# Double-buffering the half-swap staging of the rotary step in the heads block

A Trainium2 kernel in raw Bass, reviewed for correctness before it was run.

## The reference

~~~python
import jax
import jax.numpy as jnp
from jax import lax
import numpy as np
D_MODEL = 1024
BATCH = 1
SEQ = 1024
DEPTH = 1
HEAD_DIM = 64
N_HEADS = D_MODEL // HEAD_DIM
N_HEADS_SB = N_HEADS // 2
N_HEADS_DIL = N_HEADS - N_HEADS_SB
D_SB = N_HEADS_SB * HEAD_DIM
D_DIL = N_HEADS_DIL * HEAD_DIM
D_IN = 3 * D_SB + 3 * D_DIL
D_FF = 2816
DILATED_PATTERNS = ((128, 1), (512, 4), (2048, 16))
BLOCK = 128
ROPE_THETA = 10000.0
RMS_EPS = 1e-6
HALF_STEP = 0.5
kernel_name = 'hybrid_stickbreak_dilated_macaron'
def rmsnorm(x, gain):
    xf = x.astype(jnp.float32)
    y = xf * lax.rsqrt(jnp.mean(xf * xf, axis=-1, keepdims=True) + RMS_EPS)
    return (y * gain.astype(jnp.float32)).astype(x.dtype)
def swiglu(x, w_gate, w_up, w_down):
    return (jax.nn.silu(x @ w_gate) * (x @ w_up)) @ w_down
def rotary(t, positions):
    half = t.shape[-1] // 2
    inv_freq = ROPE_THETA ** (-jnp.arange(half, dtype=jnp.float32) / half)
    ang = positions.astype(jnp.float32)[:, None] * inv_freq[None, :]
    cos, sin = jnp.cos(ang), jnp.sin(ang)
    tf = t.astype(jnp.float32)
    t1, t2 = tf[..., :half], tf[..., half:]
    return jnp.concatenate([t1 * cos - t2 * sin, t2 * cos + t1 * sin], axis=-1).astype(t.dtype)
def split_heads(t, n_heads):
    b, s, _ = t.shape
    return t.reshape(b, s, n_heads, HEAD_DIM).transpose(0, 2, 1, 3)
def merge_heads(t):
    b, h, s, d = t.shape
    return t.transpose(0, 2, 1, 3).reshape(b, s, h * d)
def stick_breaking_attention(q, k, v):
    b, h, s, d = q.shape
    nb = s // BLOCK
    scale = d ** -0.5
    qb = q.reshape(b, h, nb, BLOCK, d).transpose(2, 0, 1, 3, 4)
    key_pos = jnp.arange(s)
    def one_block(args):
        q_blk, blk = args
        q_pos = blk * BLOCK + jnp.arange(BLOCK)
        z = jnp.einsum('bhqd,bhkd->bhqk', q_blk, k, preferred_element_type=jnp.float32) * scale
        mask = key_pos[None, :] < q_pos[:, None]
        log_beta = jax.nn.log_sigmoid(z)
        log_stay = jnp.where(mask, jax.nn.log_sigmoid(-z), 0.0)
        later = lax.cumsum(log_stay, axis=3, reverse=True) - log_stay
        weights = jnp.where(mask, jnp.exp(log_beta + later), 0.0)
        return jnp.einsum('bhqk,bhkd->bhqd', weights.astype(v.dtype), v)
    out = lax.map(one_block, (qb, jnp.arange(nb)))
    return out.transpose(1, 2, 0, 3, 4).reshape(b, h, s, d)
def _dilated_pattern(q, k, v, window, dilation):
    b, h, s, d = q.shape
    span = window // dilation
    n_comp = s // dilation
    nb = n_comp // BLOCK
    def to_blocks(t):
        t = t.reshape(b, h, n_comp, dilation, d).transpose(0, 1, 3, 2, 4)
        return t.reshape(b, h, dilation, nb, BLOCK, d)
    def with_previous(t):
        prev = jnp.pad(t, ((0, 0), (0, 0), (0, 0), (1, 0), (0, 0), (0, 0)))[:, :, :, :-1]
        return jnp.concatenate([prev, t], axis=4)
    qb = to_blocks(q)
    kb = with_previous(to_blocks(k))
    vb = with_previous(to_blocks(v))
    z = jnp.einsum('bhcnqd,bhcnkd->bhcnqk', qb, kb, preferred_element_type=jnp.float32) * (d ** -0.5)
    q_idx = jnp.arange(BLOCK)[:, None] + BLOCK
    k_idx = jnp.arange(2 * BLOCK)[None, :]
    dist = q_idx - k_idx
    band = (dist >= 0) & (dist <= span)
    has_prev = (jnp.arange(nb) > 0)[:, None, None] | (k_idx >= BLOCK)[None]
    valid = band[None] & has_prev
    z = jnp.where(valid, z, -jnp.inf)
    m = jnp.max(z, axis=-1, keepdims=True)
    p = jnp.exp(z - m)
    denom = jnp.sum(p, axis=-1, keepdims=True)
    o = jnp.einsum('bhcnqk,bhcnkd->bhcnqd', p, vb.astype(jnp.float32)) / denom
    lse = m + jnp.log(denom)
    def from_blocks(t):
        e = t.shape[-1]
        t = t.reshape(b, h, dilation, n_comp, e).transpose(0, 1, 3, 2, 4)
        return t.reshape(b, h, s, e)
    return from_blocks(o), from_blocks(lse)
def dilated_mixture_attention(q, k, v):
    s = q.shape[2]
    outs, lses = [], []
    for window, dilation in DILATED_PATTERNS:
        unit = BLOCK * dilation
        s_pad = -(-s // unit) * unit
        pad = ((0, 0), (0, 0), (0, s_pad - s), (0, 0))
        o, lse = _dilated_pattern(jnp.pad(q, pad), jnp.pad(k, pad), jnp.pad(v, pad), window, dilation)
        outs.append(o[:, :, :s])
        lses.append(lse[:, :, :s])
    alpha = jax.nn.softmax(jnp.stack(lses), axis=0)
    return jnp.sum(alpha * jnp.stack(outs), axis=0).astype(q.dtype)
def token_mixer(h, w_in, sb_out_norm, dil_out_norm, w_out):
    seq = h.shape[1]
    proj = h @ w_in
    cuts = [D_SB, 2 * D_SB, 3 * D_SB, 3 * D_SB + D_DIL, 3 * D_SB + 2 * D_DIL]
    q_sb, k_sb, v_sb, q_dl, k_dl, v_dl = jnp.split(proj, cuts, axis=-1)
    positions = jnp.arange(seq)
    o_sb = stick_breaking_attention(split_heads(q_sb, N_HEADS_SB), split_heads(k_sb, N_HEADS_SB),
                                    split_heads(v_sb, N_HEADS_SB))
    o_dl = dilated_mixture_attention(rotary(split_heads(q_dl, N_HEADS_DIL), positions),
                                     rotary(split_heads(k_dl, N_HEADS_DIL), positions),
                                     split_heads(v_dl, N_HEADS_DIL))
    merged = jnp.concatenate([rmsnorm(merge_heads(o_sb), sb_out_norm),
                              rmsnorm(merge_heads(o_dl), dil_out_norm)], axis=-1)
    return merged @ w_out
def setup_inputs(seed: int = 0) -> dict:
    key = jax.random.key(seed)
    ks = jax.random.split(key, 16)
    def normal(k, shape, scale):
        return jax.random.normal(k, shape, jnp.float32) * scale
    def gain(k, shape):
        return 1.0 + 0.02 * jax.random.normal(k, shape, jnp.float32)
    dm, df = D_MODEL ** -0.5, D_FF ** -0.5
    return {
        'x': normal(ks[0], (BATCH, SEQ, D_MODEL), 1.0),
        'ffn1_norm': gain(ks[1], (DEPTH, D_MODEL)),
        'ffn1_w_gate': normal(ks[2], (DEPTH, D_MODEL, D_FF), dm),
        'ffn1_w_up': normal(ks[3], (DEPTH, D_MODEL, D_FF), dm),
        'ffn1_w_down': normal(ks[4], (DEPTH, D_FF, D_MODEL), df),
        'mix_norm': gain(ks[5], (DEPTH, D_MODEL)),
        'w_in': normal(ks[6], (DEPTH, D_MODEL, D_IN), dm),
        'sb_out_norm': gain(ks[7], (DEPTH, D_SB)),
        'dil_out_norm': gain(ks[8], (DEPTH, D_DIL)),
        'w_out': normal(ks[9], (DEPTH, D_MODEL, D_MODEL), dm),
        'ffn2_norm': gain(ks[10], (DEPTH, D_MODEL)),
        'ffn2_w_gate': normal(ks[11], (DEPTH, D_MODEL, D_FF), dm),
        'ffn2_w_up': normal(ks[12], (DEPTH, D_MODEL, D_FF), dm),
        'ffn2_w_down': normal(ks[13], (DEPTH, D_FF, D_MODEL), df),
        'final_norm': gain(ks[14], (D_MODEL,)),
    }
def reference(x, ffn1_norm, ffn1_w_gate, ffn1_w_up, ffn1_w_down, mix_norm, w_in, sb_out_norm,
              dil_out_norm, w_out, ffn2_norm, ffn2_w_gate, ffn2_w_up, ffn2_w_down, final_norm):
    for layer in range(DEPTH):
        x = x + HALF_STEP * swiglu(rmsnorm(x, ffn1_norm[layer]), ffn1_w_gate[layer],
                                   ffn1_w_up[layer], ffn1_w_down[layer])
        x = x + token_mixer(rmsnorm(x, mix_norm[layer]), w_in[layer], sb_out_norm[layer],
                            dil_out_norm[layer], w_out[layer])
        x = x + HALF_STEP * swiglu(rmsnorm(x, ffn2_norm[layer]), ffn2_w_gate[layer],
                                   ffn2_w_up[layer], ffn2_w_down[layer])
    return rmsnorm(x, final_norm)
_drawn_inputs = setup_inputs
def setup_inputs(seed=0):
    import zlib
    import numpy as np
    out = dict(_drawn_inputs(seed))
    spreads = {}
    factors = {'ffn1_norm': 5.052,
     'sb_out_norm': 5.703,
     'dil_out_norm': 5.956,
     'ffn2_norm': 8.0,
     'final_norm': 2.873}
    for name, (base, spread) in spreads.items():
        noise = np.random.default_rng([zlib.crc32(name.encode()), seed]).standard_normal(out[name].shape)
        drawn = base * np.exp(spread * noise) if base else spread * noise
        out[name] = jnp.asarray(drawn.astype(out[name].dtype))
    for name, factor in factors.items():
        out[name] = (out[name] * factor).astype(out[name].dtype)
    return out
~~~

## The kernel before

This version passed the check below.

Parts that the change does not touch are left out, as marked.

~~~python
from contextlib import ExitStack
import numpy as np
import concourse.bass as bass
from concourse import mybir
F32 = mybir.dt.float32
F32R = mybir.dt.float32r
ALU = mybir.AluOpType
ACT = mybir.ActivationFunctionType
P = 128
SEQ = 1024
D = 1024
DFF = 2816
HEAD = 64
HALF = 512
TT = SEQ // P
KT = D // P
CH = 2
PAIRS = 4
GROUP = D // 2
EPS = 1e-6
SCALE = HEAD ** -0.5
NEG = -1e30
class Norm:
# ... lines 24 to 70 left out
    def lo_part(self, dve, r, bank):
        half, f = r // 2, 4 * (r % 2)
        for j in range(4):
            cols = slice(half * HALF, (half + 1) * HALF)
            dve.wait_ge(self.hi, 4 * r + j + 1)
            dve.scalar_tensor_tensor(out=self.xn_lo[:, f + j, cols], in0=self.b.ps[:, bank + j, :],
                                     scalar=self.gain[:, f + j:f + j + 1],
                                     in1=self.xn_hi[:, f + j, cols].bitcast(F32),
                                     op0=ALU.mult, op1=ALU.subtract).then_inc(self.lo, 1)
def address(eng, value):
    return value if isinstance(value, int) else eng.snap(value)
NP = DFF // (2 * P)
A11, A12, S1, S2, S3, A22, S4 = range(7)
KINDS = 7
PRODUCTS_A = 2 * KINDS
PRODUCTS_ALL = PRODUCTS_A * NP
RING = 8
BANK_OF = (0, 2, 4, 0, 0, 0, 4)
OPENS = (True, True, True, False, False, False, False)
SUM_AT = {S1: 0, S3: 2, S2: 4, S4: 6}
# ... lines 91 to 93 left out
DOWN = ((H11, "w00", 0, True, (0, 0)), (H21, "w10", 4, True, (0, 0)), (HS2, T2_AT, 0, False, (0, 1)),
        (HS1, T1_AT, 4, True, (1, 1)), (HS3, T3_AT, 0, False, (1, 1)), (HS4, "w11", 4, False, (0, 1)),
        (H22, T4_AT, 0, False, (1, 0)))
STEPS_B = len(DOWN) * NP
SLOTS_B = 6
AHEAD = 6
def ffn_block(nc, b, sem, tag, weights, norm, next_norm, t, scratch, x_src, store, load_x=False, next_weights=None,
              final_gain=None):
    with ExitStack() as ctx:
# ... lines 103 to 157 left out
        TURNS_X = ((0, 0, 0), (0, 4, 4), (1, 4, 4), (1, 0, 4))
        @block.sync
        def _(sp):
# ... lines 161 to 178 left out
            def load_op(m):
# ... lines 180 to 193 left out
                else:
                    sp.wait_ge(down_moved, 32 * NP)
                    src = t_dram[c, :, w[0], w[1], :]
                sp.dma_start(b_raw(m)[:, HALF:D], src).then_inc(op_loaded[i], 16)
            if load_x:
                for r in range(4):
                    sp.dma_start(rows[:, r, :], x_src[r * P:(r + 1) * P, :]).then_inc(row_loaded[r], 16)
                    if r == 0:
                        for dst, src in b.constants:
                            sp.dma_start(dst, src).then_inc(b.constants_loaded, 16)
                load_columns(0, 0)
                load_columns(1, 0)
# ... lines 206 to 259 left out
        def _(pool):
# ... lines 261 to 277 left out
            def h_sums(c):
                h = h_buf[c % 2]
                pool.wait_ge(h_done, 4 * (c + 1))
                if c >= 2:
                    pool.wait_ge(h_stored[1][c % 2], 16 * (c // 2))
                pool.tensor_tensor(h[:, HS1, :], h[:, H12, :], h[:, H22, :], ALU.add).then_inc(h_sum, 1)
                pool.wait_ge(h_sum, 4 * c + 1)
                pool.tensor_tensor(h[:, HS3, :], h[:, H12, :], h[:, H11, :], ALU.subtract).then_inc(h_sum, 1)
# ... lines 286 to 306 left out
        def _(act):
# ... lines 308 to 351 left out
            def operand_hi(kind):
# ... lines 353 to 357 left out
                if kind in (2, 3, 4, 5):
                    act.wait_ge(x_sum, {2: 4, 3: 9, 4: 8, 5: 10}[kind])
                act.activation(x_hi[kind], x_raw[src], ACT.Copy).then_inc(x_hi_done, 1)
            def raw_rows(r, at, f):
                for j in range(4):
# ... lines 363 to 418 left out
        def _(dve):
            def weight_lo(n):
                kind, mt = n % PRODUCTS_A // 2, n % 2
                dve.wait_ge(w_hi_done, n + 1)
                dve.tensor_tensor(ring(False, n % RING), a_raw(kind, mt), ring(True, n % RING).bitcast(F32),
                                  ALU.subtract).then_inc(w_split, 1)
            def add(c, p, at, bank):
                mt = p % 2
                dve.wait_ge(product, PRODUCTS_A * c + p + 1)
                dve.tensor_tensor(keep[:, at[mt], :], b.ps[:, bank + mt, :], keep[:, at[mt], :], ALU.add
                                  ).then_inc(added, 1)
            def gated(c, out, at, n_silu, n_added):
                dve.wait_ge(silu_done, 4 * c + n_silu)
                dve.wait_ge(added, 6 * c + n_added)
                dve.tensor_tensor(h_buf[c % 2][:, out, :], keep[:, at[1], :], keep[:, at[0], :], ALU.mult
                                  ).then_inc(h_done, 1)
            def behind(c, p):
                if p in (2, 3):
                    dve.wait_ge(copied, 6 * c + p - 1)
                    add(c, p, copied1, 2)
                if p == (3 if c > 0 else 8):
                    if c >= 2:
# ... lines 441 to 443 left out
                if p in (8, 9):
                    dve.wait_ge(copied, 6 * c + p - 3)
                    add(c, p, copied3, 4)
                if p == 9:
                    gated(c, H22, copied3, 2, 4)
                if p == 11:
                    dve.wait_ge(product, PRODUCTS_A * c + p + 1)
                    dve.wait_ge(silu_done, 4 * c + 3)
                    dve.tensor_tensor(h_buf[c % 2][:, H21, :], b.ps[:, 1, :], keep[:, silu_out, :], ALU.mult
                                      ).then_inc(h_done, 1)
                if p in (12, 13):
                    add(c, p, copied2, 4)
                if p == 13:
                    gated(c, H12, copied2, 4, 6)
# ... lines 458 to 461 left out
            def add_down(i):
                half, cols = DOWN[i][4]
                for j in range(4):
                    r = 4 * half + j
                    dve.wait_ge(step_done, 4 * (NP * (i + 1) - 1) + j + 1)
                    dve.wait_ge(back_loaded, 32)
                    at = rows[:, r, cols * HALF:(cols + 1) * HALF]
                    dve.scalar_tensor_tensor(out=at, in0=b.ps[:, DOWN[i][2] + j, :], scalar=0.5, in1=at,
                                             op0=ALU.mult, op1=ALU.add).then_inc(y_added, 1)
            def operand_lo(kind):
                src = {0: 0, 1: 1, 2: 0, 3: 0, 4: 3, 5: 1, 6: 2}[kind]
                dve.wait_ge(x_hi_done, kind + 1)
                dve.tensor_tensor(x_lo[kind], x_raw[src], x_hi[kind].bitcast(F32), ALU.subtract
                                  ).then_inc(x_split, 1)
            def normed_result(r):
                next_norm.row_reciprocal(dve, r)
                dve.scalar_tensor_tensor(out=rows[:, r, :], in0=rows[:, r, :], scalar=b.rstd[:, r:r + 1],
                                         in1=t.s_raw[:, :, :].rearrange("p a c -> p (a c)"), op0=ALU.mult,
                                         op1=ALU.mult).then_inc(normed, 1)
            def finished(r):
                if final_gain is not None:
# ... lines 483 to 493 left out
            for j in range(4):
                dve.wait_ge(norm.turned, 4 + j + 1)
                dve.tensor_scalar(x_raw[1][:, j, :], b.ps[:, 4 + j, :], norm.gain[:, 4 + j:5 + j], None, ALU.mult
                                  ).then_inc(raw_copied21, 1)
            operand_lo(0)
# ... lines 499 to 505 left out
            for j in range(4):
                dve.wait_ge(norm.turned, 12 + j + 1)
                dve.scalar_tensor_tensor(out=x_raw[0][:, j, :], in0=b.ps[:, 4 + j, :],
                                         scalar=norm.gain[:, j:j + 1], in1=x_raw[0][:, j, :], op0=ALU.mult,
                                         op1=ALU.subtract).then_inc(x_sum, 1)
            dve.wait_ge(raw_copied, 8)
            for j in range(4):
                dve.scalar_tensor_tensor(out=x_raw[3][:, j, :], in0=b.ps[:, 4 + j, :],
                                         scalar=norm.gain[:, j:j + 1], in1=x_raw[2][:, j, :], op0=ALU.mult,
                                         op1=ALU.subtract).then_inc(x_sum, 1)
            weight_lo(4)
# ... lines 517 to 629 left out
STEPS = 8
SB_KIND, DIL_KIND = 0, 1
HALVES = 6
Q, K, V = 0, 1, 2
PRODUCTS = ((Q, 0), (K, 0), (Q, 1), (K, 1), (V, 0), (V, 1))
ROTATED = 4
ROTATE_BEHIND = 1
UNITS = ((3, 2), (3, 2), (3, 3, 2), (3, 3, 2), (3, 3, 2, 0), (3, 3, 2, 0), (2, 2, 1, 0, 0), (0, 0, 1, 0, 0))
ENDS = {next(s for s in range(STEPS) if sum(map(sum, UNITS[:s + 1])) >= KT * (j + 1)): j for j in range(HALVES)}
# ... lines 639 to 646 left out
BANKS = bank_count(STEPS)
TURNS = BANKS + 2
def turn_index(s, j, v_turn):
    return 1 + bank_count(s) + j + (v_turn and s == STEPS - 1)
def wt_slot(s, j):
    return (bank_count(s) + j) % 4
def banks_back(it, kind, s, j, n):
    while j < n:
        n -= j + 1
        s -= 1
        if s < 0:
            if isinstance(it, int) and it == 0 and kind == 0:
                return None
            it, kind, s = (it, 0, STEPS - 1) if kind == 1 else (it - 1, 1, STEPS - 1)
        j = banks_of(s) - 1
    return it, kind, s, j - n
def values_done(it, kind, s, j):
    bank = banks_back(it, kind, s, j, 2)
    return bank[:3] if bank and bank[3] == banks_of(bank[2]) - 1 else None
def v_turned_in(it, kind, s, project):
    if s == 0:
        return it, kind, 1
    if s == STEPS - 1 and project:
        return it + (kind + 1) // 2, (kind + 1) % 2, 0
    return None
def units_between(s, j):
    start = sum(map(sum, UNITS[:s])) + sum(UNITS[s][:j])
    return start, start + UNITS[s][j]
def heads_block(nc, b, sem, norm, w_in, mask, log_count, cos, sin, o_dram, w_out, group_gain):
    with ExitStack() as ctx:
        def sb(name, shape, dt=F32):
            return ctx.enter_context(nc.sbuf_tensor(f"heads_{name}", shape, dt))
        cos_sb, sin_sb = sb("cos", [P, SEQ]), sb("sin", [P, SEQ])
        log_count_sb = sb("log_count", [P, SEQ])
        mask_f = sb("mask_f", [P, 4, P])
        wt = sb("wt", [P, 4, 4, 2, P], F32R)
        o_stage = sb("o_stage", [HEAD, 2, SEQ])
        w_raw, w_hi, w_lo = [b.w_raw[:, i, :, :] for i in range(2)], b.w_hi, b.w_lo
        qk_hi = [[sb(f"{n}_hi{kind}", [P, SEQ], F32R) for n in "qk"] for kind in range(2)]
        qk_lo = [[sb(f"{n}_lo{kind}", [P, SEQ], F32R) for n in "qk"] for kind in range(2)]
        v_both = [sb(f"v_both{kind}", [P, TT, 2, P], F32R) for kind in range(2)]
        o_low = sb("o_low", [HEAD, 2, P])
        v_turned = sb("v_feature_major", [P, HALF])
        weight = [[b.scaled[:, 2 * s + a, :] for a in range(2)] for s in range(2)]
        stay = [[sb(f"stay{s}{a}", [P, SEQ + 1]) for a in range(2)] for s in range(2)]
        qk_raw = [sb(f"qk_raw{i}", [P, HALF]) for i in range(2)]
        rot_swap, rot_out = sb("rot_swap", [P, HALF]), sb("rot_out", [P, HALF])
        mask_r = sb("mask_r", [P, 4, P], F32R)
        row_max, neg_max, row_sum, row_inv = (sb(n, [P, 4]) for n in ("row_max", "neg_max", "row_sum", "row_inv"))
        tables_loaded = sem("tables_loaded")
        tables_ready = sem("tables_ready")
        w_loaded = [sem(f"w_loaded{i}") for i in range(2)]
        w_hi_done, w_split = sem("w_hi_done"), sem("w_split")
        proj_ready, proj_free = sem("proj_ready"), sem("proj_free")
        sb_hi_done, sb_split = sem("sb_qk_hi_done"), sem("sb_qk_split")
        rot_swapped, rot_cos, rot_sin, rot_sum = (sem(f"rot_{n}") for n in ("swapped", "cos", "sin", "sum"))
        rot_hi_done, rot_split = sem("rot_hi_done"), sem("rot_split")
        z_ready = sem("z_ready")
        gates_ready, products_ready, sb_weights = sem("gates_ready"), sem("products_ready"), sem("sb_weights")
        dil_max, dil_negmax, dil_exp, dil_inv, dil_weights = (
            sem(f"dil_{n}") for n in ("max", "negmax", "exp", "inv", "weights"))
        scores_seen = sem("dil_scores_seen")
        turned, turn_hi_done, turn_split = sem("turned"), sem("turn_hi_done"), sem("turn_split")
        out_w_loaded = [sem(f"out_w_loaded{i}") for i in range(2)]
        out_w_hi_done, out_w_gained, out_w_split = (sem(f"out_w_{n}") for n in ("hi_done", "gained", "split"))
        pv_ready, o_low_done, o_low_sum, o_copied = (
            sem("pv_ready"), sem("o_low_done"), sem("o_low_sum"), sem("o_copied"))
        o_stored = [sem(f"o_stored{h}") for h in range(2)]
        block = ctx.enter_context(nc.Block())
        BANK_PV, BANK_TURN, BANK_PROJ = 4, 5, 7
        z_banks = [b.ps[:, 2 * a:2 * a + 2, :].rearrange("p a c -> p (a c)") for a in range(2)]
        values = b.ps[:, BANK_PV, :].rearrange("p (a n c) -> p a n c", a=2, n=2)
        def n_keys(s):
            return P * (s + 1)
        def z_first(s):
            return P if s == 4 else 0
        def z_of(s, a):
            return z_banks[a][:, z_first(s):z_first(s) + n_keys(s)]
        def first_bank(j):
            return (BANK_PV, BANK_PROJ)[j % 2]
        def pair_of(it, kind, ahead):
            k = kind + ahead
            return it + k // 2, k % 2
        def run(it, kind):
            return 2 * it + kind
        @block.sync
        def _(sp):
            def load_weights(it, kind, piece):
                n = 3 * kind + piece
                slot = n % 2
                first = address(sp, (6 * it + n) * P)
                sp.wait_ge(w_split, 2 + 6 * it + n - 1)
                sp.dma_start(w_raw[slot][:, :, :], w_in[bass.ds(first, P), :].rearrange(
                    "p (k c) -> p k c", k=KT)).then_inc(w_loaded[slot], 16)
            def load_out_weights(f):
                sp.dma_start(b.w_raw[:, f % 2, :, :], w_out[f * P:(f + 1) * P, :].rearrange(
                    "p (k c) -> p k c", k=KT)).then_inc(out_w_loaded[f % 2], 16)
            def swap_halves(it, kind, j):
                sp.wait_ge(proj_free, 1 + HALVES * run(it, kind) + j + 1)
                sp.wait_ge(rot_split, 1 + ROTATED * it + j)
                for head in range(2):
                    for part in range(2):
                        src = head * HEAD + part * 32
                        dst = head * HEAD + (1 - part) * 32
                        sp.dma_start(rot_swap[dst:dst + 32, :], qk_raw[j % 2][src:src + 32, :]
                                     ).then_inc(rot_swapped, 16)
            def store_part(it, kind, part):
                cols = slice(part * HALF, (part + 1) * HALF)
                sp.wait_ge(o_copied, 1 + STEPS * run(it, kind) + 4 * part + 4)
                for head in range(2):
                    first = address(sp, kind * GROUP + it * P + head * HEAD)
                    sp.dma_start(o_dram[bass.ds(first, HEAD), cols], o_stage[:, head, cols]
                                 ).then_inc(o_stored[part], 16)
            def one_run(it, kind, project=True, more=True):
                it1, kind1 = pair_of(it, kind, 1)
                it2, kind2 = pair_of(it, kind, 2)
                if project:
                    load_weights(it1, kind1, V)
                if kind1 == DIL_KIND:
                    swap_halves(it1, kind1, 0)
                    swap_halves(it1, kind1, 1)
                if more:
                    load_weights(it2, kind2, Q)
                if kind1 == DIL_KIND:
                    swap_halves(it1, kind1, 2)
                    swap_halves(it1, kind1, 3)
                if not project:
                    for f in range(2, KT):
                        sp.wait_ge(out_w_split, f - 1)
                        load_out_weights(f)
                store_part(it, kind, 0)
                if more:
                    load_weights(it2, kind2, K)
                elif project:
                    sp.wait_ge(w_split, 2 + 6 * PAIRS)
                    load_out_weights(0)
                    load_out_weights(1)
                store_part(it, kind, 1)
            sp.sem_inc(w_split, 4)
            sp.sem_inc(w_hi_done, 2)
            sp.sem_inc(w_loaded[0], 16)
            sp.sem_inc(w_loaded[1], 16)
            load_weights(0, 0, V)
            sp.wait_ge(b.x_stored, 16 * TT)
            for dst, src in ((mask_f[:, :, :], mask), (log_count_sb[:, :], log_count), (cos_sb[:, :], cos),
                             (sin_sb[:, :], sin)):
                sp.dma_start(dst, src).then_inc(tables_loaded, 16)
            load_weights(0, 1, Q)
            load_weights(0, 1, K)
            sp.sem_inc(o_stored[0], 32)
# ... lines 797 to 805 left out
        def _(pool):
            def products(it, s):
                for a in range(2):
                    nk = n_keys(s)
                    beta = weight[s % 2][a][:, SEQ - nk:SEQ]
                    pool.wait_ge(products_ready, 2 * STEPS * it + 2 * s + a + 1)
                    pool.tensor_tensor(beta, beta, stay[s % 2][a][:, SEQ - nk + 1:SEQ + 1], ALU.mult
                                       ).then_inc(sb_weights, 1)
            def split_weights(it, kind, piece):
# ... lines 815 to 819 left out
            def rotate_cos(it, j):
                half = PRODUCTS[j][1]
                n = ROTATED * it + j
                pool.wait_ge(proj_free, 1 + HALVES * run(it, DIL_KIND) + j + 1)
                pool.wait_ge(rot_split, 1 + n)
                pool.tensor_tensor(rot_out[:, :], qk_raw[j % 2][:, :], cos_sb[:, half * HALF:(half + 1) * HALF],
                                   ALU.mult).then_inc(rot_cos, 1)
            def projected_lo(it, j):
                piece, half = PRODUCTS[j]
                cols = slice(half * HALF, (half + 1) * HALF)
                pool.wait_ge(sb_hi_done, ROTATED * it + j + 1)
                pool.tensor_tensor(qk_lo[SB_KIND][piece][:, cols], qk_raw[j % 2][:, :],
                                   qk_hi[SB_KIND][piece][:, cols].bitcast(F32), ALU.subtract).then_inc(sb_split, 1)
            def step(it, kind, s, project=True, last=False):
                it1, kind1 = pair_of(it, kind, 1)
# ... lines 835 to 837 left out
                elif not last and kind1 == SB_KIND:
                    products(it1, 0)
                if project and ENDS.get(s, HALVES) < ROTATED:
                    if kind1 == DIL_KIND:
                        rotate_cos(it1, ENDS[s])
# ... lines 843 to 850 left out
            def split_out_weights(f):
                raw = b.w_raw[:, f % 2, :, :].rearrange("p k c -> p (k c)")
                pool.wait_ge(out_w_hi_done, f + 1)
                pool.tensor_tensor(raw, raw, group_gain[:, f:f + 1].to_broadcast([P, D]), ALU.mult
                                   ).then_inc(out_w_gained, 1)
                pool.wait_ge(out_w_gained, f + 1)
# ... lines 857 to 863 left out
            for j in range(HALVES):
                if j < ROTATED:
                    projected_lo(0, j)
                if j == 2:
# ... lines 868 to 878 left out
        def _(act):
# ... lines 880 to 922 left out
            def projected(it, kind, j, bank=BANK_PROJ):
                piece, half = PRODUCTS[j]
                cols = slice(half * HALF, (half + 1) * HALF)
                act.wait_ge(proj_ready, 1 + HALVES * run(it, kind) + j + 1)
                if piece == V:
                    act.activation(v_turned[:, :], b.ps[:, bank, :], ACT.Copy).then_inc(proj_free, 1)
                else:
                    if kind == DIL_KIND:
                        act.wait_ge(rot_split, 1 + ROTATED * it + j - (j > 0))
                    if kind == SB_KIND and (j > 1 or not (isinstance(it, int) and it == 0)):
                        act.wait_ge(sb_split, ROTATED * it + j - (j > 0))
                    act.activation(qk_raw[j % 2][:, :], b.ps[:, bank, :], ACT.Copy).then_inc(proj_free, 1)
                if piece != V and kind == SB_KIND:
                    act.wait_ge(proj_free, 1 + HALVES * run(it, kind) + j + 1)
                    act.activation(qk_hi[kind][piece][:, cols], qk_raw[j % 2][:, :], ACT.Copy).then_inc(sb_hi_done, 1)
            def split_out_weights(f):
                if f == 0:
# ... lines 940 to 943 left out
            def rotated_hi(it, j):
                piece, half = PRODUCTS[j]
                act.wait_ge(rot_sum, ROTATED * it + j + 1)
                act.activation(qk_hi[DIL_KIND][piece][:, half * HALF:(half + 1) * HALF], rot_out[:, :],
                               ACT.Copy).then_inc(rot_hi_done, 1)
            def values_low(it, kind, s):
# ... lines 950 to 952 left out
            def step(it, kind, s, project=True, last=False):
# ... lines 954 to 962 left out
                for j in range(banks_of(s)):
# ... lines 964 to 970 left out
                    if ahead and j == (0 if leads else min(1, banks_of(s) - 1)):
                        elementwise(nit, nkind, ns, 1)
                if project and kind1 == DIL_KIND and ENDS.get(s - 1, HALVES) < ROTATED:
                    rotated_hi(it1, ENDS[s - 1])
                if project and ends_before(s, banks_of(s)):
# ... lines 976 to 1010 left out
        def _(dve):
            def scan(it, s, a):
                nk = n_keys(s)
                dve.wait_ge(gates_ready, 2 * STEPS * it + 2 * s + a + 1)
                back = stay[s % 2][a][:, SEQ - nk:SEQ][:, ::-1]
                dve.tensor_tensor_scan(back, back, back, 1.0, ALU.mult, ALU.min).then_inc(products_ready, 1)
            def masked_max(it, s, a):
                nk = n_keys(s)
# ... lines 1019 to 1024 left out
                dve.tensor_tensor_reduce(weight[s % 2][a][:, keys], z_of(s, a), log_count_sb[:, keys], 1.0,
                                         -3e38, ALU.add, ALU.max, row_max[:, c:c + 1]).then_inc(dil_max, 1)
                dve.wait_ge(dil_max, 2 * STEPS * it + 2 * s + a + 1)
                dve.tensor_scalar(neg_max[:, c:c + 1], row_max[:, c:c + 1], -SCALE, None, ALU.mult
                                  ).then_inc(dil_negmax, 1)
            def normalize(it, s, a):
                nk = n_keys(s)
                keys = slice(SEQ - nk, SEQ)
                c = 2 * (s % 2) + a
                n = 2 * STEPS * it + 2 * s + a + 1
                dve.wait_ge(dil_exp, n)
                dve.reciprocal(row_inv[:, c:c + 1], row_sum[:, c:c + 1]).then_inc(dil_inv, 1)
                dve.wait_ge(dil_inv, n)
                dve.tensor_scalar(weight[s % 2][a][:, keys], weight[s % 2][a][:, keys], row_inv[:, c:c + 1], None,
                                  ALU.mult).then_inc(dil_weights, 1)
            def elementwise(it, kind, s, a):
                if kind == SB_KIND:
                    scan(it, s, a)
                else:
                    masked_max(it, s, a)
            def weights_lo(it, kind, s, j, v_turn):
                n = 1 + TURNS * run(it, kind) + turn_index(s, j, v_turn)
                bank = BANK_TURN + turn_index(s, j, v_turn) % 2
                dve.wait_ge(turn_hi_done, n + 1)
                tiles = len(turned_tiles(s, j))
                dve.tensor_tensor(wt[:, wt_slot(s, j), 0:tiles, 1, :],
                                  b.ps[:, bank, 0:tiles * P].rearrange("p (t c) -> p t c", c=P),
                                  wt[:, wt_slot(s, j), 0:tiles, 0, :].bitcast(F32), ALU.subtract
                                  ).then_inc(turn_split, 1)
            def v_lo_part(it, kind, half, n, bank):
                dve.wait_ge(turn_hi_done, n + 1)
                part = slice(4 * half, 4 * half + 4)
                dve.tensor_tensor(v_both[kind][:, part, :, HEAD:P],
                                  b.ps[:, bank, :].rearrange("p (t h c) -> p t h c", h=2, c=HEAD),
                                  v_both[kind][:, part, :, 0:HEAD].bitcast(F32), ALU.subtract
                                  ).then_inc(turn_split, 1)
            def values_out(it, kind, s):
                if s % 4 == 0:
                    dve.wait_ge(o_stored[s // 4], 32 * (run(it, kind) + 1))
                n = STEPS * run(it, kind) + s + 1
                dve.wait_ge(o_low_done, n)
                dve.tensor_tensor(o_low[:, :, :], values[0:HEAD, :, 1, :], o_low[:, :, :], ALU.add
                                  ).then_inc(o_low_sum, 1)
                dve.wait_ge(o_low_sum, n)
                dve.tensor_tensor(o_stage[:, :, s * P:(s + 1) * P], values[0:HEAD, :, 0, :], o_low[:, :, :], ALU.add
                                  ).then_inc(o_copied, 1)
            def rotate(it, j):
                half = PRODUCTS[j][1]
                cols = slice(half * HALF, (half + 1) * HALF)
                n = ROTATED * it + j
                dve.wait_ge(rot_swapped, 64 * (n + 1))
                dve.tensor_tensor(rot_swap[:, :], rot_swap[:, :], sin_sb[:, cols], ALU.mult).then_inc(rot_sin, 1)
                dve.wait_ge(rot_sin, n + 1)
                dve.wait_ge(rot_cos, n + 1)
                dve.tensor_tensor(rot_out[:, :], rot_out[:, :], rot_swap[:, :], ALU.add).then_inc(rot_sum, 1)
            def rotated_lo(it, j):
                piece, half = PRODUCTS[j]
                cols = slice(half * HALF, (half + 1) * HALF)
                dve.wait_ge(rot_hi_done, ROTATED * it + j + 1)
                dve.tensor_tensor(qk_lo[DIL_KIND][piece][:, cols], rot_out[:, :],
                                  qk_hi[DIL_KIND][piece][:, cols].bitcast(F32), ALU.subtract
                                  ).then_inc(rot_split, 1)
            def step(it, kind, s, project=True, last=False):
                it1, kind1 = pair_of(it, kind, 1)
                nit, nkind, ns = (it, kind, s + 1) if s < STEPS - 1 else (it1, kind1, 0)
                ahead = not (last and s == STEPS - 1)
                rot = None
                if project and kind1 == DIL_KIND and ENDS.get(s - 1, HALVES) < ROTATED:
                    rot = (it1, ENDS[s - 1])
                leads = nkind == DIL_KIND
                if ahead and leads:
                    elementwise(nit, nkind, ns, 0)
                if v_turned_in(it, kind, s, project):
                    i = turn_index(s, -1, True)
                    v_lo_part(*v_turned_in(it, kind, s, project), 1 + TURNS * run(it, kind) + i, BANK_TURN + i % 2)
                for j in range(banks_of(s)):
                    weights_lo(it, kind, s, j, project)
                    if values_done(it, kind, s, j):
                        values_out(*values_done(it, kind, s, j))
                    if ahead and not leads and j == 0:
                        elementwise(nit, nkind, ns, 0)
                    if ahead and j == (0 if leads else min(1, banks_of(s) - 1)):
                        elementwise(nit, nkind, ns, 1)
                    if j == min(ROTATE_BEHIND, banks_of(s) - 1) and rot:
                        rotate(*rot)
                if ahead and nkind == DIL_KIND:
                    normalize(nit, ns, 0)
                    normalize(nit, ns, 1)
                if rot:
                    rotated_lo(*rot)
                if last and s == STEPS - 1:
                    values_out(it, kind, s)
            def one_run(it, kind, first=0, end=STEPS, project=True, last=False):
                for s in range(first, end):
                    step(it, kind, s, project, last)
            norm.lo_part(dve, 2, 0)
            for j in range(HALVES):
                if j == 0:
                    norm.lo_part(dve, 3, 0)
                if j == 4:
# ... lines 1125 to 1141 left out
        def _(pe):
            def project(it, kind, u0, u1, bank=BANK_PROJ, ahead=0):
                for u in range(u0, u1):
# ... lines 1145 to 1147 left out
                    hi, lo = w_hi[n % 2], w_lo[n % 2]
                    cols = slice(half * HALF, (half + 1) * HALF)
                    out = b.ps[:, bank, :]
                    if k == 0:
                        pe.wait_ge(w_split, 2 + 6 * it + n + 1)
                        if not (ahead and j == 0):
                            pe.wait_ge(proj_free, 1 + HALVES * run(it, kind) + j - ahead)
                    pe.matmul(out, hi[:, k, :], norm.xn_hi[:, k, cols], start=(k == 0), stop=False)
                    pe.matmul(out, hi[:, k, :], norm.xn_lo[:, k, cols], start=False, stop=False)
                    last = pe.matmul(out, lo[:, k, :], norm.xn_hi[:, k, cols], start=False, stop=(k == KT - 1))
                    if k == KT - 1:
                        last.then_inc(proj_ready, 1)
            def scores(it, kind, s):
                (q_hi, k_hi), (q_lo, k_lo) = qk_hi[kind], qk_lo[kind]
                if s in (0, 4):
                    if kind == SB_KIND:
                        pe.wait_ge(sb_split, ROTATED * it + (2 if s == 0 else 4))
                    else:
                        pe.wait_ge(rot_split, 1 + ROTATED * it + (2 if s == 0 else 4))
                if s > 0 or kind == DIL_KIND:
                    before = (it, kind, s - 1) if s > 0 else (it, SB_KIND, STEPS - 1)
# ... lines 1169 to 1204 left out
            def turn_v(it, kind, half, bank, before):
                pe.wait_ge(proj_free, 1 + HALVES * run(it, kind) + ROTATED + half + 1)
                if before is not None:
                    pe.wait_ge(turn_split, before)
# ... lines 1209 to 1249 left out
            pe.sem_inc(o_copied, 1)
            pe.sem_inc(rot_split, 1)
            pe.sem_inc(z_ready, 1)
            norm.turn(pe, 2, 0)
            for j in range(HALVES):
# ... lines 1255 to 1257 left out
                if j == 0:
                    norm.turn(pe, 3, 0, 12)
                if j == ROTATED:
                    turn_v(0, 0, 0, BANK_TURN + 1, None)
            pe.wait_ge(tables_ready, 1)
# ... lines 1263 to 1279 left out
OQ = 256
def output_block(nc, b, sem, w_split_buffers, o_split_buffers, o_dram, x_dram):
    with ExitStack() as ctx:
        def sb(name, shape, dt=F32):
            return ctx.enter_context(nc.sbuf_tensor(f"out_{name}", shape, dt))
# ... lines 1285 to 1296 left out
        QUARTERS = SEQ // OQ
        BANK_SUM = (7, 4, 5, 6)
        SUMS_BEHIND = {1: 0, 3: 1, 9: 2, 15: 3}
        def features(group):
            return slice(group * (KT // 2), (group + 1) * (KT // 2))
        COLS = 2 * OQ // P
# ... lines 1303 to 1328 left out
        def _(pool):
            for n in range(2 * QUARTERS):
                first = n % 2 * (KT // 2)
                pool.wait_ge(o_squared, n + 1)
                pool.tensor_tensor(o_sq[:, first:first + 2, :], o_sq[:, first:first + 2, :],
                                   o_sq[:, first + 2:first + 4, :], ALU.add).then_inc(o_halved, 1)
                pool.wait_ge(o_halved, n + 1)
                pool.tensor_tensor(o_sq[:, first, :], o_sq[:, first, :], o_sq[:, first + 1, :], ALU.add
                                   ).then_inc(o_folded, 1)
        @block.scalar
# ... lines 1339 to 1364 left out
        def _(dve):
# ... lines 1366 to 1373 left out
            def reciprocals(q):
                cols = slice(q * COLS, (q + 1) * COLS)
                dve.wait_ge(root_done, q + 1)
                dve.reciprocal(rstd[:, cols], root[:, cols]).then_inc(rstd_done, 1)
            dve.memset(ones[:, :], 1.0).then_inc(ones_set, 1)
            quarter(0)
            reciprocals(0)
            quarter(1)
            for t in range(TT):
# ... lines 1383 to 1391 left out
                for half in range(2):
                    cols = slice(half * HALF, (half + 1) * HALF)
                    for group in range(2):
                        m = 4 * t + 2 * half + group
# ... lines 1396 to 1460 left out
def build(nc, a, out):
    x_dram = nc.dram_tensor("x_between", [SEQ, D], F32, kind="Internal").ap()
    o_dram = nc.dram_tensor("o_between", [D, SEQ], F32, kind="Internal").ap()
    with ExitStack() as ctx:
        def sem(name):
            return ctx.enter_context(nc.semaphore(name))
        def sb(name, shape, dt=F32):
            return ctx.enter_context(nc.sbuf_tensor(name, shape, dt))
        b = Buffers()
        b.ps = ctx.enter_context(nc.psum_tensor("banks", [P, 8, HALF], F32))
# ... lines 1471 to 1485 left out
        scratch = (nc.dram_tensor("h_operands", [NP, P, 7, HALF], F32, kind="Internal").ap(),
                   nc.dram_tensor("down_operands", [NP, P, 2, 2, HALF], F32, kind="Internal").ap())
        with ExitStack() as first:
            t = FfnTiles(lambda name, shape, dt=F32: first.enter_context(nc.sbuf_tensor(f"ffn1_{name}", shape, dt)))
# ... lines 1490 to 1493 left out
        with nc.sbuf_tensor("x_second", [P, TT * D], F32) as work:
            b.x = work[:, :].rearrange("p (t d) -> p t d", d=D)
            with (nc.sbuf_tensor("out_o_hi", [P, KT, SEQ], F32R) as o_hi,
                  nc.sbuf_tensor("out_o_lo", [P, KT, SEQ], F32R) as o_lo):
                output_block(nc, b, sem, b.first_pair, (o_hi, o_lo), o_dram, x_dram)
            with ExitStack() as second:
                t = FfnTiles(lambda name, shape, dt=F32: second.enter_context(
                    nc.sbuf_tensor(f"ffn2_{name}", shape, dt)), work)
                ffn_block(nc, b, sem, "ffn2", (a["ffn2_w_gate"], a["ffn2_w_up"], a["ffn2_w_down"]), ffn2_norm,
                          final_norm, t, scratch, x_dram, out, final_gain=a["final_norm"])
def kernel(**inputs):
# ... lines 1505 to 1528 left out
    a = {k[3:]: nc.dram_tensor(k, v.shape, F32, kind="ExternalInput").ap() for k, v in arrays.items()}
    out = nc.dram_tensor("out_dram", [SEQ, D], F32, kind="ExternalOutput").ap()
# ... lines 1531 to 1534 left out
~~~

## The change

The rotary embedding of the dilated heads needs a copy of each projected query or key half with its 32-partition halves exchanged, which four DMAs on the sync queue build in `rot_swap`. The change gives that copy two buffers chosen by `j % 2`, matching `qk_raw`. The sync engine no longer waits for the previous rotation to finish, so the swap for product j+1 can start as soon as its projection is copied out of PSUM. This should take DMA latency off the path to the rotation.

~~~diff
--- before.py
+++ after.py
@@ -689,9 +689,9 @@
         v_turned = sb("v_feature_major", [P, HALF])
         weight = [[b.scaled[:, 2 * s + a, :] for a in range(2)] for s in range(2)]
         stay = [[sb(f"stay{s}{a}", [P, SEQ + 1]) for a in range(2)] for s in range(2)]
         qk_raw = [sb(f"qk_raw{i}", [P, HALF]) for i in range(2)]
-        rot_swap, rot_out = sb("rot_swap", [P, HALF]), sb("rot_out", [P, HALF])
+        rot_swap, rot_out = [sb(f"rot_swap{i}", [P, HALF]) for i in range(2)], sb("rot_out", [P, HALF])
         mask_r = sb("mask_r", [P, 4, P], F32R)
         row_max, neg_max, row_sum, row_inv = (sb(n, [P, 4]) for n in ("row_max", "neg_max", "row_sum", "row_inv"))
         tables_loaded = sem("tables_loaded")
         tables_ready = sem("tables_ready")
@@ -742,14 +742,13 @@
                 sp.dma_start(b.w_raw[:, f % 2, :, :], w_out[f * P:(f + 1) * P, :].rearrange(
                     "p (k c) -> p k c", k=KT)).then_inc(out_w_loaded[f % 2], 16)
             def swap_halves(it, kind, j):
                 sp.wait_ge(proj_free, 1 + HALVES * run(it, kind) + j + 1)
-                sp.wait_ge(rot_split, 1 + ROTATED * it + j)
                 for head in range(2):
                     for part in range(2):
                         src = head * HEAD + part * 32
                         dst = head * HEAD + (1 - part) * 32
-                        sp.dma_start(rot_swap[dst:dst + 32, :], qk_raw[j % 2][src:src + 32, :]
+                        sp.dma_start(rot_swap[j % 2][dst:dst + 32, :], qk_raw[j % 2][src:src + 32, :]
                                      ).then_inc(rot_swapped, 16)
             def store_part(it, kind, part):
                 cols = slice(part * HALF, (part + 1) * HALF)
                 sp.wait_ge(o_copied, 1 + STEPS * run(it, kind) + 4 * part + 4)
@@ -1072,12 +1071,12 @@
                 half = PRODUCTS[j][1]
                 cols = slice(half * HALF, (half + 1) * HALF)
                 n = ROTATED * it + j
                 dve.wait_ge(rot_swapped, 64 * (n + 1))
-                dve.tensor_tensor(rot_swap[:, :], rot_swap[:, :], sin_sb[:, cols], ALU.mult).then_inc(rot_sin, 1)
+                dve.tensor_tensor(rot_swap[j % 2][:, :], rot_swap[j % 2][:, :], sin_sb[:, cols], ALU.mult).then_inc(rot_sin, 1)
                 dve.wait_ge(rot_sin, n + 1)
                 dve.wait_ge(rot_cos, n + 1)
-                dve.tensor_tensor(rot_out[:, :], rot_out[:, :], rot_swap[:, :], ALU.add).then_inc(rot_sum, 1)
+                dve.tensor_tensor(rot_out[:, :], rot_out[:, :], rot_swap[j % 2][:, :], ALU.add).then_inc(rot_sum, 1)
             def rotated_lo(it, j):
                 piece, half = PRODUCTS[j]
                 cols = slice(half * HALF, (half + 1) * HALF)
                 dve.wait_ge(rot_hi_done, ROTATED * it + j + 1)
~~~

## The check

The check is the build for the chip, then a run in the instruction-level simulator with its race detector on. The run must end, and the outputs must be finite and agree with the reference within bounds. The ways it can end:

A. it passes
B. a data race: two accesses to the same memory (SBUF, PSUM or DRAM) that nothing orders, a PSUM bank conflict among them
C. a semaphore race: a wait that different increments can meet, or an increment or clear that is not ordered with a wait and can change what the wait sees
D. deadlock or hang: instructions wait on each other for ever, whether the build finds the cycle, the simulator stops, or the run times out
E. NaN or inf turns up in an output or on the way
F. wrong values: finite, but they differ from the reference by more than the check allows
G. a read of memory that was never written or still holds another tile's data, or an access out of bounds
H. the build refuses the kernel: no space, an operand or instruction that the hardware rules do not allow, or a check of the builder such as low-precision accumulation
I. the chip stops the program with an error

## The review, before the run

**Which products rotate when.** The step totals of `UNITS` are 5, 5, 8, 8, 8, 8, 5, 1, so `ENDS` is {1:0, 2:1, 3:2, 4:3, 5:4, 7:5}. Product 0 is copied out in step 1 and product 1 in step 2. DVE runs `rotate(it1, 0)` in step 2 and `rotate(it1, 1)` in step 3.

**Reuse of `rot_swap[j % 2]`: safe if the swap count is sound.**
- Swap 2 overwrites buffer 0 after `proj_free` for j=2.
- That ACT copy first waits `rot_split, 1 + ROTATED * it + j - (j > 0)`, which is 1+4it+1, so `rotated_lo(0)` is done and the add has read buffer 0.
- Swap 3 likewise follows `rotated_lo(1)`.
- Swaps 0 and 1 of the next pair follow 1+4(it+1), so every earlier rotation is finished.

**`qk_raw[j % 2]`.** The same wait covers its reuse. It also relies on rotate's wait proving that the swap DMA has finished reading.

**`rot_out`.** It is still single. `rotate_cos` keeps `rot_split, 1 + n`, so product 1's cosine write follows `rotated_lo(0)`. Safe.

**`rot_sin` and `rot_sum`.** One increment per rotation, all in DVE order. Safe.

**`rot_swapped`: the place that deserves the least trust.** It is still one semaphore for both buffers. Each swap issues four DMAs of 16, and the reader waits `dve.wait_ge(rot_swapped, 64 * (n + 1))`.

The removed line `sp.wait_ge(rot_split, 1 + ROTATED * it + j)` kept at most one swap in flight. When a wait for 64(n+1) was pending, no other swap could add to the count.

Now swap 1 needs only `proj_free, 1 + HALVES * run + 2`. ACT's copy of product 1 waits `rot_split, 1 + 4*it + 0`, which is already true from the previous pair. Nothing there depends on swap 0 being complete.

For it=0, swap 0 should bring the count to 64 and swap 1 to 128. With both in flight, 48 from swap 0 and 16 from swap 1 also make 64. DVE could then multiply `rot_swap[0]` while one 32-partition block is still arriving. Partial increments of several DMAs could add up to it as well.

The sync queue does not repair this. The Trainium skill's page on DMA bandwidth and descriptors says completion is not FIFO per issuing engine. It asks for one semaphore per in-flight slot.

**Could program order still separate the swaps?** It would if ACT ran `projected(1)` after `rotated_hi(0)`, because that waits `rot_sum` and hence rotate(0).
- `rotated_hi` stands after the bank loop of step 2.
- `UNITS[2]` is (3, 3, 2), running 10→13→16→18, so product 1 ends in group 1.
- `wt` holds four tiles per bank and step 2 has six, so there are two banks and group 1 comes before bank 1.
- The copy is therefore most likely inside the loop, ahead of `rotated_hi(0)`.
- DVE reaches `rotate(0)` only after `weights_lo` of bank 1. That needs ACT's turn of the bank, probably issued after the copy. Swap 1 can therefore be released before DVE even reaches rotate(0)'s wait.

`ends_before` is not shown, so this is a reading of its name and use. Products 1→2 and 2→3 have the same pattern.

**Other semaphore habits.** `w_loaded`, `out_w_loaded` and `o_stored` are one per slot or part. `rot_swapped` did not get that treatment.

**Space.** The new buffer costs 2 KiB per partition. The visible heads tiles come to about 115 KiB before the shared `xn` and weight buffers. It is tight, and some sizes are hidden, but it probably fits.

**Deadlock.** A wait was removed and none added. Every remaining SP wait was there before.

**Shapes and numerics.** The four DMAs fill all 128 partitions of either buffer. Both DVE inputs start at partition 0, and the arithmetic is unchanged.

**Actual values in one run.** Swap 0 is issued a step earlier and will usually have landed, so the numbers would probably be right. The fault is one of ordering, for the detector to report.

Chances: A 10%, B 11%, C 70%, D 1%, E 0%, F 1%, G 1%, H 6%, I 0%.

Forecast: C

## The result

The version failed with a semaphore race.

~~~text
SemaphoreRace: DVE (I-8024) waits for semaphore $169 rot_swapped >= 64, which can be met by SP (I-6457) (incremented it to 16), SP (I-6458) (incremented it to 32), SP (I-6459) (incremented it to 48), SP (I-6460) (incremented it to 64) and also by SP (I-6460) (incremented it to 64), SP (I-6464) (incremented it to 80), SP (I-6465) (incremented it to 96), SP (I-6466) (incremented it to 112): on hardware the wait may pass after either.
~~~

## The repair

A later version passed the same check. Against the failing version:

~~~diff
--- before.py
+++ after.py
@@ -693,19 +693,20 @@
         rot_swap, rot_out = [sb(f"rot_swap{i}", [P, HALF]) for i in range(2)], sb("rot_out", [P, HALF])
         mask_r = sb("mask_r", [P, 4, P], F32R)
         row_max, neg_max, row_sum, row_inv = (sb(n, [P, 4]) for n in ("row_max", "neg_max", "row_sum", "row_inv"))
         tables_loaded = sem("tables_loaded")
         tables_ready = sem("tables_ready")
         w_loaded = [sem(f"w_loaded{i}") for i in range(2)]
         w_hi_done, w_split = sem("w_hi_done"), sem("w_split")
         proj_ready, proj_free = sem("proj_ready"), sem("proj_free")
         sb_hi_done, sb_split = sem("sb_qk_hi_done"), sem("sb_qk_split")
-        rot_swapped, rot_cos, rot_sin, rot_sum = (sem(f"rot_{n}") for n in ("swapped", "cos", "sin", "sum"))
+        rot_swapped = [sem(f"rot_swapped{i}") for i in range(2)]
+        rot_cos, rot_sin, rot_sum = (sem(f"rot_{n}") for n in ("cos", "sin", "sum"))
         rot_hi_done, rot_split = sem("rot_hi_done"), sem("rot_split")
         z_ready = sem("z_ready")
         gates_ready, products_ready, sb_weights = sem("gates_ready"), sem("products_ready"), sem("sb_weights")
         dil_max, dil_negmax, dil_exp, dil_inv, dil_weights = (
             sem(f"dil_{n}") for n in ("max", "negmax", "exp", "inv", "weights"))
         scores_seen = sem("dil_scores_seen")
         turned, turn_hi_done, turn_split = sem("turned"), sem("turn_hi_done"), sem("turn_split")
         out_w_loaded = [sem(f"out_w_loaded{i}") for i in range(2)]
         out_w_hi_done, out_w_gained, out_w_split = (sem(f"out_w_{n}") for n in ("hi_done", "gained", "split"))
@@ -742,19 +743,19 @@
                 sp.dma_start(b.w_raw[:, f % 2, :, :], w_out[f * P:(f + 1) * P, :].rearrange(
                     "p (k c) -> p k c", k=KT)).then_inc(out_w_loaded[f % 2], 16)
             def swap_halves(it, kind, j):
                 sp.wait_ge(proj_free, 1 + HALVES * run(it, kind) + j + 1)
                 for head in range(2):
                     for part in range(2):
                         src = head * HEAD + part * 32
                         dst = head * HEAD + (1 - part) * 32
                         sp.dma_start(rot_swap[j % 2][dst:dst + 32, :], qk_raw[j % 2][src:src + 32, :]
-                                     ).then_inc(rot_swapped, 16)
+                                     ).then_inc(rot_swapped[j % 2], 16)
             def store_part(it, kind, part):
                 cols = slice(part * HALF, (part + 1) * HALF)
                 sp.wait_ge(o_copied, 1 + STEPS * run(it, kind) + 4 * part + 4)
                 for head in range(2):
                     first = address(sp, kind * GROUP + it * P + head * HEAD)
                     sp.dma_start(o_dram[bass.ds(first, HEAD), cols], o_stage[:, head, cols]
                                  ).then_inc(o_stored[part], 16)
             def one_run(it, kind, project=True, more=True):
                 it1, kind1 = pair_of(it, kind, 1)
@@ -1065,19 +1066,19 @@
                 dve.tensor_tensor(o_low[:, :, :], values[0:HEAD, :, 1, :], o_low[:, :, :], ALU.add
                                   ).then_inc(o_low_sum, 1)
                 dve.wait_ge(o_low_sum, n)
                 dve.tensor_tensor(o_stage[:, :, s * P:(s + 1) * P], values[0:HEAD, :, 0, :], o_low[:, :, :], ALU.add
                                   ).then_inc(o_copied, 1)
             def rotate(it, j):
                 half = PRODUCTS[j][1]
                 cols = slice(half * HALF, (half + 1) * HALF)
                 n = ROTATED * it + j
-                dve.wait_ge(rot_swapped, 64 * (n + 1))
+                dve.wait_ge(rot_swapped[j % 2], 64 * (ROTATED // 2 * it + j // 2 + 1))
                 dve.tensor_tensor(rot_swap[j % 2][:, :], rot_swap[j % 2][:, :], sin_sb[:, cols], ALU.mult).then_inc(rot_sin, 1)
                 dve.wait_ge(rot_sin, n + 1)
                 dve.wait_ge(rot_cos, n + 1)
                 dve.tensor_tensor(rot_out[:, :], rot_out[:, :], rot_swap[j % 2][:, :], ALU.add).then_inc(rot_sum, 1)
             def rotated_lo(it, j):
                 piece, half = PRODUCTS[j]
                 cols = slice(half * HALF, (half + 1) * HALF)
                 dve.wait_ge(rot_hi_done, ROTATED * it + j + 1)
                 dve.tensor_tensor(qk_lo[DIL_KIND][piece][:, cols], rot_out[:, :],
~~~

## Why

**The lines.** Three things bear on the fault, and the race comes from the last two. The swap now has two buffers, `rot_swap[j % 2]`. The line `sp.wait_ge(rot_split, 1 + ROTATED * it + j)` is gone. Yet every swap still ends in `.then_inc(rot_swapped, 16)` on a single semaphore, and DVE still waits on the running total, `dve.wait_ge(rot_swapped, 64 * (n + 1))`.

**Which wait.** The message names the value 64. From `n = ROTATED * it + j`, 64 * (n + 1) = 64 holds only for n = 0, so this is the first rotation, it = 0 and j = 0. Swap 0 issues four DMAs of 16, the ones the tool lists with totals 16, 32, 48 and 64. The next increments of `rot_swapped` in sync order belong to swap 1, and the tool lists three of them, at 80, 96 and 112.

**The second way to 64.** One DMA of swap 0 (I-6460) and three of swap 1 (I-6464, I-6465, I-6466) also add up to 4 × 16 = 64. Three of the four 32-partition blocks of `rot_swap[0]` may then still be missing when DVE multiplies it.

**Why the old code was clean.** With the removed line, swap j waited for the `rot_split` of product j − 1. That comes from `rotated_lo`, which stands after `rotate` on DVE. Swap 1 could not start until the wait for 64 had passed, so only swap 0 could meet it.

**Why nothing else held swap 1 back.** Its remaining wait is on `proj_free`. ACT's copy of product 1 waits for `rot_split` at 1 + 4 * it + 0, which is already reached for j = 1. Had that copy stood after `rotated_hi` of product 0 on ACT, it would have followed `rot_sum` and so the rotation, and the report could not have arisen. The report therefore settles that the copy stands ahead of `rotated_hi(0)`, which the review called most likely.

**The repair.** `rot_swapped = [sem(f"rot_swapped{i}") for i in range(2)]`, the increment on `rot_swapped[j % 2]`, and the wait `64 * (ROTATED // 2 * it + j // 2 + 1)` work as one change.
- Each semaphore gets two swaps a pair, 128 in all. The waits on index 0 are 64 and 128 for it = 0, then 192 for it = 1, which match.
- Swap 2 shares index 0 with swap 0. It needs ACT's copy of product 2, which waits for `rot_split` at 1 + 4 * it + 1, that is, for `rotated_lo(0)`. The wait for swap 0 has passed by then.
- Swap 3 follows `rotated_lo(1)` in the same way. Swaps 0 and 1 of the next pair need 1 + 4 * (it + 1), after all four rotations.

So at most one swap per semaphore is in flight while its wait is pending. This is a cure, since a passed wait again proves that its own four DMAs landed. The removed sync wait stays removed and both buffers stay. Splitting `rot_cos, rot_sin, rot_sum` into their own line changes nothing in behaviour.

**Not settled.** The tool reports one wait. By the code, the waits for j = 1 and j = 2 have the same weakness against swaps 2 and 3; no separate report shows it. Nor is it shown whether the values would have been wrong in a run.

## On a chip

It could do harm on a chip: DVE could multiply `rot_swap[0]` before all its blocks have landed, which would give wrong rotated queries (the even rotated products in `PRODUCTS`, 0 and 2, are Q). This rests on the Trainium skill's page on DMA bandwidth and descriptors, which reports stale data on trn2 when two DMAs in flight share one semaphore, and on the code; how often the timing of this kernel would allow it is not run.

## The review in hindsight

The forecast was right, in letter and in cause. The deciding step was to ask what the removed line had guaranteed besides protection of the buffer: "kept at most one swap in flight". The review then added increments of two swaps to reach 64. Its split was 48 from swap 0 and 16 from swap 1, while the tool's is 16 and 48; the mechanism is the same.

It also tested whether program order could still separate the swaps, and used the `UNITS` totals to place ACT's copy of product 1 ahead of `rotated_hi(0)`. It marked this as a reading, since `ends_before` is not printed, and the report bears it out. The doubt about space came to nothing: the repaired version keeps the second buffer and passes.

## What to carry to other kernels

When a buffer is doubled and the wait that serialised its loads is removed, check the completion semaphore as well as the data. A cumulative DMA count names a particular load only if no later load on the same semaphore can add to it before that load and all earlier ones have landed. Give each in-flight slot its own semaphore, recompute the wait value per slot, and confirm that the slot's next load is ordered behind the wait on its previous one.
